# Per-chunk state-update matmuls of the HGRN2 mixer: 64-row operands in place of a zero-padded key buffer, with a new layout of the products in PSUM

A Trainium2 kernel in raw Bass, reviewed for correctness before it was run.

## The reference

~~~python
import jax, jax.numpy as jnp
from jax import lax
import numpy as np
D_MODEL = 1024
BATCH = 1
SEQ = 2048
DEPTH = 1
A_HEADS = 4
A_DK = 128
A_DV = 128
A_QK = A_HEADS * A_DK
A_WIDTH = A_HEADS * A_DV
CHUNK = 64
B_HEADS = 8
B_KV_HEADS = 2
B_HEAD_DIM = 64
B_GROUP = B_HEADS // B_KV_HEADS
B_WIDTH = B_HEADS * B_HEAD_DIM
B_KV = B_KV_HEADS * B_HEAD_DIM
WINDOW = 128
BLOCK = 128
MIX_WIDTH = A_WIDTH + B_WIDTH
D_FF = -(-8 * D_MODEL // (3 * 256)) * 256
EPS = 1e-6
IN_SIZES = (A_QK, A_QK, A_WIDTH, A_WIDTH, B_WIDTH, B_KV, B_KV)
IN_COLS = sum(IN_SIZES)
SPLITS = tuple(int(s) for s in np.cumsum(IN_SIZES)[:-1])
kernel_name = 'hymba_hgrn2_swa_sink_alibi_block'
def rmsnorm(x, g):
    xf = x.astype(jnp.float32)
    y = xf * lax.rsqrt(jnp.mean(xf * xf, axis=-1, keepdims=True) + EPS)
    return (y * g.astype(jnp.float32)).astype(x.dtype)
def hgrn2_mixer(q, f_logit, i, g, lb, norm_g):
    bsz, s, _ = q.shape
    n = s // CHUNK
    f32 = jnp.float32
    qf = jax.nn.silu(q.astype(f32))
    forget = lb + (1.0 - lb) * jax.nn.sigmoid(f_logit.astype(f32))
    key = 1.0 - forget
    log_f = jnp.log(forget)
    def chunks(t, d):
        return t.reshape(bsz, n, CHUNK, A_HEADS, d).transpose(0, 3, 1, 2, 4)
    q_c = chunks(qf, A_DK)
    k_c = chunks(key, A_DK)
    v_c = chunks(i.astype(f32), A_DV)
    b = jnp.cumsum(chunks(log_f, A_DK), axis=3)
    b_last = b[:, :, :, -1:, :]
    q_dec = q_c * jnp.exp(b)
    k_intra = k_c * jnp.exp(-b)
    k_state = k_c * jnp.exp(b_last - b)
    causal = jnp.tril(jnp.ones((CHUNK, CHUNK), dtype=bool))
    a = jnp.where(causal, jnp.einsum('bhnck,bhnsk->bhncs', q_dec, k_intra), 0.0)
    o_intra = jnp.einsum('bhncs,bhnsv->bhncv', a, v_c)
    upd = jnp.einsum('bhnsk,bhnsv->bhnkv', k_state, v_c)
    decay = jnp.exp(b_last[:, :, :, 0, :])
    def step(state, inp):
        dec, u = inp
        return dec[..., None] * state + u, state
    s0 = jnp.zeros((bsz, A_HEADS, A_DK, A_DV), f32)
    _, s_prev = lax.scan(step, s0, (jnp.moveaxis(decay, 2, 0), jnp.moveaxis(upd, 2, 0)))
    s_prev = jnp.moveaxis(s_prev, 0, 2)
    o = o_intra + jnp.einsum('bhnck,bhnkv->bhncv', q_dec, s_prev)
    o = o.transpose(0, 2, 3, 1, 4).reshape(bsz, s, A_HEADS, A_DV)
    o = o * lax.rsqrt(jnp.mean(o * o, axis=-1, keepdims=True) + EPS)
    o = o.reshape(bsz, s, A_WIDTH) * norm_g.astype(f32) * jax.nn.silu(g.astype(f32))
    return o.astype(q.dtype)
def alibi_slopes():
    return jnp.exp2(-(8.0 / B_HEADS) * jnp.arange(1, B_HEADS + 1, dtype=jnp.float32))
def swa_sink_attention(q, k, v, sinks, norm_g):
    bsz, s, _ = q.shape
    nb = s // BLOCK
    f32 = jnp.float32
    qb = q.reshape(bsz, nb, BLOCK, B_KV_HEADS, B_GROUP, B_HEAD_DIM)
    kb = k.reshape(bsz, nb, BLOCK, B_KV_HEADS, B_HEAD_DIM)
    vb = v.reshape(bsz, nb, BLOCK, B_KV_HEADS, B_HEAD_DIM)
    def with_prev(t):
        prev = jnp.pad(t, ((0, 0), (1, 0), (0, 0), (0, 0), (0, 0)))[:, :-1]
        return jnp.concatenate([prev, t], axis=2)
    kk = with_prev(kb)
    vv = with_prev(vb)
    scores = jnp.einsum('bnqhgd,bnshd->bnhgqs', qb, kk).astype(f32) * (B_HEAD_DIM ** -0.5)
    qi = jnp.arange(BLOCK)[:, None]
    kj = jnp.arange(2 * BLOCK)[None, :]
    dist = qi + BLOCK - kj
    key_pos = jnp.arange(nb)[:, None] * BLOCK - BLOCK + kj
    valid = ((dist >= 0) & (dist < WINDOW))[None] & (key_pos >= 0)[:, None, :]
    slopes = alibi_slopes().reshape(B_KV_HEADS, B_GROUP)
    scores = scores - slopes[:, :, None, None] * dist.astype(f32)
    scores = jnp.where(valid[None, :, None, None], scores, -jnp.inf)
    sink = sinks.astype(f32).reshape(B_KV_HEADS, B_GROUP)[None, None, :, :, None, None]
    m = jnp.maximum(jnp.max(scores, axis=-1, keepdims=True), sink)
    p = jnp.exp(scores - m)
    p = p / (jnp.sum(p, axis=-1, keepdims=True) + jnp.exp(sink - m))
    o = jnp.einsum('bnhgqs,bnshd->bnqhgd', p, vv.astype(f32))
    o = o.reshape(bsz, s, B_WIDTH)
    return rmsnorm(o, norm_g).astype(q.dtype)
def setup_inputs(seed: int = 0) -> dict:
    key = jax.random.key(seed)
    ks = jax.random.split(key, 13)
    f32 = jnp.float32
    nrm = lambda k, shape, scale: jax.random.normal(k, shape, f32) * scale
    return {
        'x': jax.random.normal(ks[0], (BATCH, SEQ, D_MODEL), f32),
        'ln1_g': 1.0 + nrm(ks[1], (DEPTH, D_MODEL), 0.02),
        'w_in': nrm(ks[2], (DEPTH, D_MODEL, IN_COLS), D_MODEL ** -0.5),
        'lb_logits': nrm(ks[3], (DEPTH + 1, A_QK), 0.1),
        'hgrn_norm_g': 1.0 + nrm(ks[4], (DEPTH, A_WIDTH), 0.02),
        'attn_sinks': nrm(ks[5], (DEPTH, B_HEADS), 0.5),
        'attn_norm_g': 1.0 + nrm(ks[6], (DEPTH, B_WIDTH), 0.02),
        'w_out': nrm(ks[7], (DEPTH, MIX_WIDTH, D_MODEL), MIX_WIDTH ** -0.5),
        'ln2_g': 1.0 + nrm(ks[8], (DEPTH, D_MODEL), 0.02),
        'w_gate': nrm(ks[9], (DEPTH, D_MODEL, D_FF), D_MODEL ** -0.5),
        'w_up': nrm(ks[10], (DEPTH, D_MODEL, D_FF), D_MODEL ** -0.5),
        'w_down': nrm(ks[11], (DEPTH, D_FF, D_MODEL), D_FF ** -0.5),
        'final_g': 1.0 + nrm(ks[12], (D_MODEL,), 0.02),
    }
def reference(x, ln1_g, w_in, lb_logits, hgrn_norm_g, attn_sinks, attn_norm_g, w_out, ln2_g, w_gate, w_up, w_down, final_g):
    lower_bounds = jnp.cumsum(jax.nn.softmax(lb_logits.astype(jnp.float32), axis=0), axis=0)
    h = x
    for l in range(DEPTH):
        u = rmsnorm(h, ln1_g[l])
        proj = u @ w_in[l]
        a_q, a_f, a_i, a_g, b_q, b_k, b_v = jnp.split(proj, SPLITS, axis=-1)
        y_a = hgrn2_mixer(a_q, a_f, a_i, a_g, lower_bounds[l], hgrn_norm_g[l])
        y_b = swa_sink_attention(b_q, b_k, b_v, attn_sinks[l], attn_norm_g[l])
        h = h + jnp.concatenate([y_a, y_b], axis=-1) @ w_out[l]
        u = rmsnorm(h, ln2_g[l])
        h = h + (jax.nn.silu(u @ w_gate[l]) * (u @ w_up[l])) @ w_down[l]
    return rmsnorm(h, final_g)
_drawn_inputs = setup_inputs
def setup_inputs(seed=0):
    import zlib
    import numpy as np
    out = dict(_drawn_inputs(seed))
    spreads = {}
    factors = {'lb_logits': 8.0,
     'hgrn_norm_g': 8.0,
     'attn_sinks': 3.336,
     'attn_norm_g': 4.602,
     'ln2_g': 4.975,
     'final_g': 2.888}
    for name, (base, spread) in spreads.items():
        noise = np.random.default_rng([zlib.crc32(name.encode()), seed]).standard_normal(out[name].shape)
        drawn = base * np.exp(spread * noise) if base else spread * noise
        out[name] = __import__('jax').numpy.asarray(drawn.astype(out[name].dtype))
    for name, factor in factors.items():
        out[name] = (out[name] * factor).astype(out[name].dtype)
    return out
~~~

## The kernel before

This version passed the check below.

Parts that the change does not touch are left out, as marked.

~~~python
from contextlib import ExitStack
import concourse.bass as bass
from concourse import mybir
F32 = mybir.dt.float32
F32R = mybir.dt.float32r
I32 = mybir.dt.int32
ALU = mybir.AluOpType
ACT = mybir.ActivationFunctionType
AX_X = mybir.AxisListType.X
P = 128
T = 512
TB = T // P
CHUNK = 64
NCH = T // CHUNK
HEADS = 4
KV = 2
PAIRS = 4
BLOCK = 128
EPS = 1e-6
MASKED = -1e30
STEPS = PAIRS * TB
IN_GROUPS = 22
K_SLOT, V_SLOT = 0, 2
Q_SLOT = (1, 3, 8, 13)
F_SLOT = (4, 9, 14, 18)
SPLIT = 7
OUT_A = 22
A_UNITS = 4
A_KS = ((0, 1), (2, 4), (5, 6), (3, 7))
A_PLAN = {22: (0, 1), 23: (2,), 24: (4, 5), 25: (6,), 26: (7, 3)}
A_LAST = (1, 4, 6, 3)
XT_SLOT = 19
SLOTS = 27
SCORE, PROBS, P_TURN, PV = 2, 3, 4, 5
BV_TURN = 3
SWA_SUM, SWA_MUL = 21, 22
KEY_PRODUCTS, V_TURN, KEYS, UPDATE, OUTPUT, NORM_SUM, NORM_MUL = 2, 3, 3, 4, 5, 6, 7
PREP_PART = 3
FINAL_SUM, FINAL_TURN = 0, 2
# ... lines 40 to 61 left out
def block_program(nc, x, ln1_g, w_in, lb_logits, hgrn_norm_g, attn_sinks, attn_norm_g, w_out, ln2_g,
                  w_gate, w_up, w_down, final_g, out):
    S, D = x.shape[1], x.shape[2]
    FF = w_gate.shape[2]
    NSB = S // T
    KD = D // P
    KF = FF // P
    CS = D // P
    assert S % T == 0 and KD == 8 and KF % 2 == 0 and TB == CS // 2
    DOWN_PARTS = [min(8, KF - k) for k in range(0, KF, 8)]
    ND = len(DOWN_PARTS)
    OUT_B = OUT_A + A_UNITS
    FFN0 = OUT_B + CS - 4
    DOWN0 = FFN0 + 2 * KF
    UNITS = DOWN0 + CS * ND
    assert DOWN_PARTS[1] == 8
    assert UNITS % 2 == 0 and DOWN0 % 2 == 0 and FFN0 % 2 == 0 and (2 * ND) % 2 == 0
    UH = UNITS // 2
    GROUPS = DOWN0
    DPARTS = CS * ND
    x_t = x.rearrange("o (n p) d -> (o n) p d", p=P)
    x_half = x.rearrange("o (n p) (h d) -> (o n) h p d", p=P, h=2)
    out_t = out.rearrange("o (n p) d -> (o n) p d", p=P)
    w_in_k = w_in.rearrange("o (k p) n -> (o p) k n", p=P)
    w_out_k = w_out.rearrange("o (k p) n -> (o p) k n", p=P)
    w_gate_k = w_gate.rearrange("o (k p) n -> (o p) k n", p=P)
    w_up_k = w_up.rearrange("o (k p) n -> (o p) k n", p=P)
    w_down_k = w_down.rearrange("o (k p) n -> (o p) k n", p=P)
    with ExitStack() as ctx:
        def sb(name, shape, dt=F32):
            return ctx.enter_context(nc.sbuf_tensor(name, shape, dt))
        def sem(name):
            return ctx.enter_context(nc.semaphore(name))
        def sems(name, n):
            return [sem(f"{name}{i}") for i in range(n)]
        h = sb("h", [P, KD, T])
        uhi = sb("uhi", [P, KD, T], F32R)
        ulo = sb("ulo", [P, KD, T], F32R)
        raw = [sb(f"raw{i}", [P, 8, P]) for i in range(2)]
        whi = [sb(f"whi{i}", [P, 8, P], F32R) for i in range(2)]
        wlo = [sb(f"wlo{i}", [P, 8, P], F32R) for i in range(2)]
        xs = [sb(f"xs{i}", [P, D]) for i in range(2)]
        os_ = [sb(f"os{i}", [P, D]) for i in range(2)]
        keyz = sb("keyz", [P, KV, 2, T + BLOCK])
        vals = sb("vals", [P, TB + 1, KV * 64])
        kstz = sb("kstz", [P, TB, 2, P])
        g1row = sb("g1row", [P, D])
        state = sb("state", [P, HEADS, P])
        gu = [sb(f"gu{i}", [P, T]) for i in range(2)]
        dist = sb("dist", [P, 2 * BLOCK])
        dist0 = sb("dist0", [P, 2 * BLOCK])
        ident = sb("ident", [P, P])
        ones = sb("ones", [P, P])
        causal = sb("causal", [P, P])
        g2 = sb("g2", [P, KD]); gf = sb("gf", [P, KD])
        ga = sb("ga", [P, HEADS]); gb = sb("gb", [P, PAIRS])
        lbl = sb("lbl", [P, 2, HEADS]); lbs = sb("lbs", [P, 4, HEADS])
        f_mul = sb("f_mul", [P, HEADS]); f_add = sb("f_add", [P, HEADS])
        sinks = sb("sinks", [P, 8]); nsinks = sb("nsinks", [P, 8])
        epst = sb("epst", [P, 1])
        xss = sb("xss", [P, 1]); xnrm = sb("xnrm", [P, 1]); xrn = sb("xrn", [P, 1])
        nrm = sb("nrm", [P, TB]); rnrm = sb("rnrm", [P, TB])
        hnrm = sb("hnrm", [P, TB]); hrnrm = sb("hrnrm", [P, TB])
        snrm = sb("snrm", [P, TB]); srnrm = sb("srnrm", [P, TB])
        mx = sb("mx", [P, 2]); nm = sb("nm", [P, 2, 2]); nms = sb("nms", [P, 2])
        es = sb("es", [P, 2]); rs = sb("rs", [P, 2, 2]); den = sb("den", [P, 2]); rd = sb("rd", [P, 2])
        act_at = nc.sbuf_base
        act_at = (act_at + 31) // 32 * 32
        ctx.enter_context(nc.sbuf_tensor("arena", [P, 2 * KF, T], F32))
        ahi = nc.alloc_sbuf_tensor_at("ahi", [P, KF, T], F32R, offset=act_at)
        alo = nc.alloc_sbuf_tensor_at("alo", [P, KF, T], F32R, offset=act_at + KF * T * 4)
        yhi, ylo = ahi, alo
        free_tiles = [act_at + 4 * T * k for k in list(range(KD, KF)) + list(range(KF + KD, 2 * KF))]
        if len(free_tiles) < 28:
            extra = ctx.enter_context(nc.sbuf_tensor("extra", [P, 28 - len(free_tiles), T], F32))
            base = nc.sbuf_base - 4 * T * (28 - len(free_tiles))
            free_tiles += [base + 4 * T * k for k in range(28 - len(free_tiles))]
        def tile(name, shape=(P, T)):
            return nc.alloc_sbuf_tensor_at(name, list(shape), F32, offset=free_tiles.pop(0))
        forget, key, cuminv, gateq, ivT, iv, sqo = (
            tile(n) for n in ("forget", "key", "cuminv", "gateq", "ivT", "iv", "sqo"))
        kstate = forget
        amask = tile("amask", (P, TB, P))
# ... lines 145 to 160 left out
        M = [ctx.enter_context(nc.psum_tensor(f"M{i}", [P, T], F32)) for i in range(4)]
        X = [ctx.enter_context(nc.psum_tensor(f"X{i}", [P, T], F32)) for i in range(4)]
        LAST_BANKS = (X[2:4], M[2:4], M[0:2], X[0:2])
        s_par = sem("s_par")
        s_idn = sem("s_idn")
        s_ini = sem("s_ini")
        s_ini2 = sem("s_ini2")
        s_ini3 = sem("s_ini3")
# ... lines 169 to 238 left out
        s_ktr = sem("s_ktr")
        s_kz = sem("s_kz")
        s_a = sem("s_a")
        s_am = sem("s_am")
# ... lines 243 to 245 left out
        s_o = sem("s_o")
        s_sq = sem("s_sq")
        s_y1 = sem("s_y1")
        s_asum = sem("s_asum")
        s_aroot = sem("s_aroot")
        s_arr = sem("s_arr")
        s_amul = sem("s_amul")
        s_ya = sem("s_ya")
        s_yahi = sem("s_yahi")
        s_yalo = sem("s_yalo")
        s_h = sem("s_h")
        s_hsq = sem("s_hsq")
        s_hacc = sem("s_hacc")
        s_gate = sems("s_gate", 2)
        s_up = sems("s_up", 2)
        s_silu = sems("s_silu", 2)
        s_prod = sems("s_prod", 2)
        s_ahi = sems("s_ahi", 2)
        s_alo = sems("s_alo", 2)
        s_h2 = sems("s_h2", 2)
        s_h2sq = sems("s_h2sq", 2)
        s_h2acc = sems("s_h2acc", 2)
        s_fin = sems("s_fin", 2)
        s_ftr = sem("s_ftr")
        s_osa = sem("s_osa")
        s_osb = sem("s_osb")
        INI, DST = 10, 4
        block = ctx.enter_context(nc.Block())
        def wait_group_read(eng, it, slot):
            a, part = head_part(slot)
            if slot == K_SLOT:
                eng.wait_ge(s_k, it * 4 + 4)
            elif slot == V_SLOT:
                eng.wait_ge(s_bvT, it + 1)
            elif slot in Q_SLOT:
                eng.wait_ge(s_q, it * PAIRS + Q_SLOT.index(slot) + 1)
            else:
                eng.wait_ge((s_tf, s_qs, s_iv, s_gs)[part], it * HEADS + a + 1)
        def wait_unit_used(eng, it, n):
            eng.wait_ge(s_group, it * GROUPS + n - 1)
        def over_superblocks(eng, prologue, body):
            prologue()
            if NSB > 1:
                with eng.Fori(0, NSB - 1) as it:
                    body(it, False)
            body(NSB - 1, True)
        @block.sync
        def _(sp):
            sp.dma_start(g1row[:, :], ln1_g[0, :].partition_broadcast(P)).then_inc(s_g1, 16)
            def load(it, s, k, src, nb=8, dst=None):
                if not is_first(it * UH + k):
                    sp.wait_ge(s_lo[s], it * UH + k)
                sp.dma_start(raw[s][:, 0:nb, :] if dst is None else dst, src).then_inc(s_raw[s], 16)
# ... lines 299 to 314 left out
            for dst, src in ((g2, ln2_g), (ga, hgrn_norm_g), (gb, attn_norm_g)):
                sp.dma_start(dst[:, :], src.rearrange("o (k p) -> p (o k)", p=P),
                             allow_slow_non_contiguous=True).then_inc(s_par, 16)
            sp.dma_start(gf[:, :], final_g.rearrange("(k p) -> p k", p=P),
                         allow_slow_non_contiguous=True).then_inc(s_par, 16)
            for l in range(2):
                sp.dma_start(lbl[:, l, :], lb_logits[l, :].rearrange("(k p) -> p k", p=P),
                             allow_slow_non_contiguous=True).then_inc(s_par, 16)
            sp.dma_start(sinks[:, :], attn_sinks[0, :].partition_broadcast(P)).then_inc(s_par, 16)
            def prologue():
# ... lines 325 to 328 left out
            def body(it, final):
# ... lines 330 to 344 left out
                with sp.Fori(0, CS // 2) as cc:
# ... lines 346 to 349 left out
                    for m in range(2 * ND):
                        half, part = divmod(m, ND)
                        k0, nb = 8 * part, DOWN_PARTS[part]
                        load(it, m % 2, cc * ND + DOWN0 // 2 + m // 2,
# ... lines 354 to 358 left out
        def _(pe):
            mm, tr = nc.tensor.matmul, nc.tensor.transpose
            def product(bank, s, hi, lo, kb, first, last):
                mm(bank, whi[s][:, kb, :], hi, start=first, stop=False)
                mm(bank, whi[s][:, kb, :], lo, start=False, stop=False)
                return mm(bank, wlo[s][:, kb, :], hi, start=False, stop=last)
            def spread(bank, factors, done):
                for b in range(TB):
                    last = mm(bank[:, b * P:(b + 1) * P], factors[:, b:b + 1].broadcast_to([P, P]), ident[:, :],
                              start=True, stop=True)
                last.then_inc(done, 1)
            def sums_spread(bank, squares, done):
                mm(bank[:, :], ones[:, :], squares, start=True, stop=True).then_inc(done, 1)
            def sums(bank, squares, done):
                for b in range(TB):
                    last = mm(bank[:, b:b + 1], squares[:, b * P:(b + 1) * P], ones[:, 0:1], start=True, stop=True)
                last.then_inc(done, 1)
            def prep(it, b, tile=xs[1]):
# ... lines 377 to 396 left out
            def out_a(it, k, first, last_k):
                n = [k in ks for ks in A_KS].index(True)
                unit = OUT_A + n
                kk = A_KS[n].index(k)
# ... lines 401 to 419 left out
            def scores(it, i):
                p, b = divmod(i, TB)
                if i == 0:
                    pe.wait_ge(s_k, it * 4 + 4)
# ... lines 424 to 427 left out
                for par in range(2):
                    last = mm(X[0][:, par * 2 * BLOCK:(par + 1) * 2 * BLOCK], qT[p][:, b * P:(b + 1) * P],
                              keyz[:, p // 2, par, b * P:b * P + 2 * BLOCK], start=True, stop=True)
                last.then_inc(s_score, 1)
            def p_turn(it, i):
# ... lines 433 to 440 left out
            def pv(it, i):
                p, b = divmod(i, TB)
                g = p // 2
                pe.wait_ge(s_pT, it * STEPS + i + 1)
                if b == 0 and p:
                    pe.wait_ge(s_oT, it * PAIRS + p)
                for par in range(2):
                    for kb in range(2):
                        last = mm(M[3][64 * par:64 * par + 64, b * P:(b + 1) * P],
                                  vals[:, b + kb, 64 * g:64 * g + 64],
                                  pT[i % 2][:, (2 * par + kb) * P:(2 * par + kb + 1) * P],
# ... lines 452 to 454 left out
                pe.wait_ge(s_iv, it * HEADS + a + 1)
                if a:
                    pe.wait_ge(s_ya, it * HEADS + a)
                else:
                    pe.wait_ge(s_osb, it * TB + 1)
                for b in range(TB):
                    last = tr(X[3][:, b * P:(b + 1) * P], ivT[:, b * P:(b + 1) * P], ident[:, :])
                last.then_inc(s_ivtr, 1)
            def keys(it, a):
                pe.wait_ge(s_key, it * HEADS + a + 1)
                pe.wait_ge(s_qdec, it * HEADS + a + 1)
                if a:
                    pe.wait_ge(s_y1, it * HEADS + a)
                else:
                    pe.wait_ge(s_osa, it * TB + 1)
                for b in range(TB):
                    last = mm(X[2][:, b * P:(b + 1) * P], key[:, b * P:(b + 1) * P],
                              qdec[a % 2][:, b * P:(b + 1) * P], start=True, stop=True)
                last.then_inc(s_a, 1)
            def key_turn(it, a):
                pe.wait_ge(s_kst, it * HEADS + a + 1)
                pe.wait_ge(s_ivt, it * HEADS + a + 1)
                for b in range(TB):
                    last = tr(X[3][:, b * P:(b + 1) * P], kstate[:, b * P:(b + 1) * P], ident[:, :])
                last.then_inc(s_ktr, 1)
            def update(it, a):
                pe.wait_ge(s_kz, it * 2 * HEADS + 2 * a + 2)
                pe.wait_ge(s_am, it * HEADS + a + 1)
                for half in range(2):
                    for n in range(4):
                        b, c = divmod(4 * half + n, 2)
                        last = mm(X[2 + half][:, n * P:(n + 1) * P], kstz[:, b, c, :], iv[:, b * P:(b + 1) * P],
                                  start=True, stop=True)
                    last.then_inc(s_upd, 1)
            def output(it, a):
                pe.wait_ge(s_st, it * NCH * HEADS + NCH * a + 4)
                for b in range(TB):
                    mm(X[2][:, b * P:(b + 1) * P], iv[:, b * P:(b + 1) * P], amask[:, b, :],
                       start=(b == 0), stop=False, skip_group_check=True)
                for n in range(NCH):
                    if n > 4:
                        pe.wait_ge(s_st, it * NCH * HEADS + NCH * a + n)
                    before = state[:, a, :] if n == 0 else st[(n - 1) // 4][:, (n - 1) % 4, :]
                    last = mm(X[2][:, n * CHUNK:(n + 1) * CHUNK], before,
                              qdec[a % 2][:, n * CHUNK:(n + 1) * CHUNK],
                              start=False, stop=(n == NCH - 1), skip_group_check=True)
                last.then_inc(s_o, 1)
            def head_sum(it, a):
                pe.wait_ge(s_sq, it * HEADS + a + 1)
                pe.wait_ge(s_st, it * NCH * HEADS + NCH * a + NCH)
                sums(X[3], sqo, s_asum)
            def head_mul(it, a):
                pe.wait_ge(s_arr, it * HEADS + a + 1)
                spread(X[3], hrnrm, s_amul)
            def x_turn(it, j):
                half, b = divmod(j, TB)
                pe.wait_ge(s_xh[b], it * 32 + 16 * half + 16)
                if j:
                    pe.wait_ge(s_xT, it * 2 * TB + j)
# ... lines 514 to 629 left out
            def prologue():
                pe.wait_ge(s_idn, 3)
                for b in range(TB):
                    prep(0, b, first_x[b])
                pe.wait_ge(s_ini, INI)
                slots(0, 0, SPLIT)
            over_superblocks(pe, prologue, body)
        @block.scalar
        def _(act):
            A = nc.scalar.activation
# ... lines 640 to 642 left out
            def make_hi(it, s, k, nb=8):
                act.wait_ge(s_raw[s], it * (UH * 16) + k * 16 + 16)
                A(whi[s][:, 0:nb, :], raw[s][:, 0:nb, :], ACT.Copy).then_inc(s_hi[s], 1)
            def prep(it, b, src=xs[0], dump=xdump):
                if is_first(it):
# ... lines 648 to 655 left out
            def first_hi(b):
                for half in range(2):
                    act.wait_ge(s_ptr0, 2 * b + half + 1)
                    A(uhi[:, 4 * half:4 * half + 4, b * P:(b + 1) * P],
                      X[2 + half][:, :].rearrange("p (c t) -> p c t", c=4), ACT.Copy).then_inc(s_xuhi, 1)
            def head_group(it, a, part, bank):
                if part == 0:
                    if a:
                        act.wait_ge(s_ktr, it * HEADS + a)
                    A(forget[:, :], bank, ACT.Tanh, scale=0.5).then_inc(s_tf, 1)
                if part == 1:
                    if a:
                        act.wait_ge(s_qdec, it * HEADS + a)
                    A(gateq[:, :], bank, ACT.Tanh, scale=0.5).then_inc(s_tq, 1)
                if part == 2:
                    if a:
                        act.wait_ge(s_ivtr, it * HEADS + a)
                    A(ivT[:, :], bank, ACT.Copy).then_inc(s_iv, 1)
                if part == 3:
                    if a >= 2:
                        act.wait_ge(s_yalo, it * HEADS + a - 1)
                    A(gate[a % 2][:, :], bank, ACT.Tanh, scale=0.5).then_inc(s_tg, 1)
            def iv_turn(it, a):
                act.wait_ge(s_ivtr, it * HEADS + a + 1)
                if a:
                    act.wait_ge(s_o, it * HEADS + a)
                A(iv[:, :], X[3][:, :], ACT.Copy).then_inc(s_ivt, 1)
            def key_turn(it, a):
                act.wait_ge(s_ktr, it * HEADS + a + 1)
                if a:
                    act.wait_ge(s_upd, it * 2 * HEADS + 2 * a)
                for c in range(2):
                    r = slice(64 * c, 64 * c + 64)
                    A(kstz[r, :, c, :], X[3][r, :].rearrange("p (b k) -> p b k", b=TB),
                      ACT.Copy).then_inc(s_kz, 1)
            def output(it, a):
                act.wait_ge(s_o, it * HEADS + a + 1)
                if a:
                    act.wait_ge(s_asum, it * HEADS + a)
                A(sqo[:, :], X[2][:, :], ACT.Square).then_inc(s_sq, 1)
            def head_sum(it, a):
                act.wait_ge(s_asum, it * HEADS + a + 1)
                if a:
                    act.wait_ge(s_arr, it * HEADS + a)
                A(hnrm[:, :], X[3][:, 0:TB], ACT.Sqrt, scale=1.0 / P, bias=epst[:, 0:1]).then_inc(s_aroot, 1)
            def head_mul(it, a):
                act.wait_ge(s_ya, it * HEADS + a + 1)
                A(yhi[:, a, :], gate[a % 2][:, :], ACT.Copy).then_inc(s_yahi, 1)
            def scores(it, i):
                w = i % 2
                act.wait_ge(s_nms, it * STEPS + i + 1)
                if i:
                    act.wait_ge(s_den, it * STEPS + i)
                for par in range(2):
                    half = pr[w][:, par * 256:(par + 1) * 256]
                    A(half, half, ACT.Exp, scale=0.125, bias=nm[:, w, par:par + 1],
                      accum_out=rs[:, w, par:par + 1])
                A(es[:, :], nms[:, :], ACT.Exp).then_inc(s_exp, 1)
            def p_turn(it, i):
                act.wait_ge(s_ptr, it * STEPS + i + 1)
                if i >= 2:
                    act.wait_ge(s_pv, it * STEPS + i - 1)
                A(pT[i % 2][:, :], X[1][:, :], ACT.Copy).then_inc(s_pT, 1)
            def pv(it, i):
                if i % TB == TB - 1:
# ... lines 721 to 723 left out
            def swa_hi(it, p):
                act.wait_ge(s_yb, it * PAIRS + p + 1)
                A(yhi[:, HEADS + p, :], oT[p][:, :], ACT.Copy).then_inc(s_ybhi, 1)
            def x_turn(it, j):
                half, b = divmod(j, TB)
                act.wait_ge(s_xtr, it * 2 * TB + j + 1)
                A(h[:, 4 * half:4 * half + 4, b * P:(b + 1) * P],
                  X[0][:, :].rearrange("p (c t) -> p c t", c=4), ACT.Copy).then_inc(s_xT, 1)
            def final_sum(it):
                act.wait_ge(s_nsum, it * 2 + 2)
                act.wait_ge(s_rroot, it * 2 + 1)
                A(nrm[:, :], X[1][:, 0:TB], ACT.Sqrt, scale=1.0 / D, bias=epst[:, 0:1]).then_inc(s_root, 1)
            def final_turn(it, b, banks):
                act.wait_ge(s_rroot, it * 2 + 2)
                act.wait_ge(s_ftr, it * 2 * TB + 2 * b + 1)
                act.wait_ge(s_out[b % 2], it * 32 + 16 * (b // 2) + 16)
                A(os_[b % 2][:, 0:D // 2], banks[0][:, :], ACT.Copy, scale=rnrm[:, b:b + 1]).then_inc(s_osa, 1)
            def store(it, b):
                act.wait_ge(s_osa, it * TB + b + 2)
# ... lines 743 to 745 left out
            def slots(it, first, end, former=None):
                for slot in range(first, end):
# ... lines 748 to 757 left out
                    if slot == V_SLOT:
                        A(ivT[:, :], bank, ACT.Copy).then_inc(s_bvT, 1)
                    if slot == BV_TURN:
                        act.wait_ge(s_vtr, it + 1)
                        act.wait_ge(s_vcar, it + 1)
                        A(vals[:, 1:TB + 1, :], X[1][:, :].rearrange("p (b k) -> p b k", b=TB),
                          ACT.Copy).then_inc(s_vals, 1)
                    if slot in Q_SLOT:
                        A(qT[Q_SLOT.index(slot)][:, :], bank, ACT.Copy).then_inc(s_q, 1)
                    a, part = head_part(slot)
                    if a is not None:
# ... lines 769 to 797 left out
            def out_b(it):
                wait_unit_used(act, it, OUT_B + 1)
                make_hi(it, (OUT_B + 1) % 2, (OUT_B + 1) // 2)
                for c in range(CS):
# ... lines 802 to 805 left out
                    act.wait_ge(s_h, it * KD + c + 1)
                    A(uhi[:, c, :], h[:, c, :], ACT.Copy, scale=g2[:, c:c + 1]).then_inc(s_uhi, 1)
                    if c >= 2:
                        act.wait_ge(s_hacc, it * KD + c - 1)
# ... lines 810 to 856 left out
            def prologue():
# ... lines 858 to 865 left out
                first_hi(TB - 1)
                act.wait_ge(s_ini, INI)
                act.wait_ge(s_ini2, 3)
                A(lbs[:, 0:2, :], lbs[:, 2:4, :], ACT.Exp).then_inc(s_ini3, 1)
# ... lines 870 to 872 left out
        def _(dve):
            V = nc.vector
# ... lines 875 to 926 left out
            def scores(it, i):
                p, b = divmod(i, TB)
                w = i % 2
                dve.wait_ge(s_score, it * STEPS + i + 1)
# ... lines 931 to 935 left out
                for par in range(2):
                    slope = 2.0 ** -(2 * p + par + 1)
                    half = slice(par * 256, (par + 1) * 256)
                    last = V.scalar_tensor_tensor(out=pr[w][:, half], in0=d[:, :], scalar=8.0 * slope,
                                                  in1=X[0][:, half], op0=ALU.mult, op1=ALU.add)
# ... lines 941 to 950 left out
            def head_group(it, a, part, bank):
                n = it * HEADS + a
                w = a % 2
                if part == 0:
# ... lines 955 to 960 left out
                    for c in range(NCH):
                        r = slice(c * CHUNK, (c + 1) * CHUNK)
                        last = V.tensor_tensor_scan(cum[w][:, r], forget[:, r], ones[:, 0:CHUNK], 1.0, ALU.mult, ALU.mult)
                    last.then_inc(s_cum, 1)
                if part == 1:
# ... lines 966 to 973 left out
                if part in (1, 2):
                    half = slice((part - 1) * (T // 2), part * (T // 2))
                    dve.wait_ge(s_cum, n + 1)
                    if a:
# ... lines 978 to 981 left out
                    V.scalar_tensor_tensor(out=gate[w][:, :], in0=gate[w][:, :], scalar=1.0, in1=bank,
                                           op0=ALU.add, op1=ALU.mult).then_inc(s_gs, 1)
            def keys(it, a):
                n = it * HEADS + a
                dve.wait_ge(s_a, n + 1)
                if a:
                    dve.wait_ge(s_o, n)
                V.tensor_tensor(amask[:, :, :].bitcast(I32),
                                X[2][:, :].rearrange("p (b c) -> p b c", b=TB).bitcast(I32),
                                causal[:, :].bitcast(I32).rearrange("p (o c) -> p o c", o=1)
                                .broadcast_to([P, TB, P]), ALU.bitwise_and).then_inc(s_am, 1)
            def update(it, a):
                n = it * HEADS + a
                s0 = it * (NCH * HEADS) + NCH * a
                if a:
                    dve.wait_ge(s_scar, n)
                    dve.wait_ge(s_o, n)
                for c in range(NCH):
                    if c % 4 == 0:
                        dve.wait_ge(s_upd, it * 2 * HEADS + 2 * a + c // 4 + 1)
                    before = state[:, a, :] if c == 0 else st[(c - 1) // 4][:, (c - 1) % 4, :]
                    if c:
                        dve.wait_ge(s_st, s0 + c)
                    last_token = (c + 1) * CHUNK - 1
                    V.scalar_tensor_tensor(out=st[c // 4][:, c % 4, :], in0=before,
                                           scalar=cum[a % 2][:, last_token:last_token + 1],
                                           in1=X[2 + c // 4][:, (c % 4) * P:(c % 4 + 1) * P],
                                           op0=ALU.mult, op1=ALU.add).then_inc(s_st, 1)
            def output(it, a):
                n = it * HEADS + a
                dve.wait_ge(s_sq, n + 1)
                dve.wait_ge(s_gs, n + 1)
                V.scalar_tensor_tensor(out=gate[a % 2][:, :], in0=X[2][:, :], scalar=ga[:, a:a + 1],
                                       in1=gate[a % 2][:, :], op0=ALU.mult, op1=ALU.mult).then_inc(s_y1, 1)
            def head_sum(it, a):
                n = it * HEADS + a
                dve.wait_ge(s_aroot, n + 1)
                if a:
                    dve.wait_ge(s_amul, n)
                V.reciprocal(hrnrm[:, :], hnrm[:, :]).then_inc(s_arr, 1)
            def head_mul(it, a):
                n = it * HEADS + a
                dve.wait_ge(s_amul, n + 1)
                dve.wait_ge(s_y1, n + 1)
                V.tensor_tensor(gate[a % 2][:, :], gate[a % 2][:, :], X[3][:, :], ALU.mult).then_inc(s_ya, 1)
            def head_lo(it, a):
                dve.wait_ge(s_yahi, it * HEADS + a + 1)
                V.tensor_tensor(ylo[:, a, :], gate[a % 2][:, :], yhi[:, a, :].bitcast(F32),
                                ALU.subtract).then_inc(s_yalo, 1)
            def swa_mul(it, p):
                dve.wait_ge(s_osq, it * PAIRS + p + 1)
                V.scalar_tensor_tensor(out=oT[p][:, :], in0=oT[p][:, :], scalar=gb[:, p:p + 1],
                                       in1=X[1][:, :], op0=ALU.mult, op1=ALU.mult).then_inc(s_yb, 1)
# ... lines 1035 to 1196 left out
            def prologue():
                for b in range(TB):
                    prep(0, b, first_x[b], first_x[b])
                    if b:
                        prep_split(0, b - 1)
                    if b < 2:
                        make_lo(0, b, 0)
                prep_split(0, TB - 1)
                dve.wait_ge(s_ini, INI)
                dve.wait_ge(s_dst, DST)
                parameters()
                slots(0, 0, SPLIT)
            dve.wait_ge(s_g1, 16)
            over_superblocks(dve, prologue, body)
        @block.gpsimd
        def _(pool):
            G = nc.gpsimd
            for s in s_h2acc:
                pool.sem_inc(s, 1)
            G.memset(ident[:, :], 0.0).then_inc(s_idn, 1)
            G.memset(epst[:, :], EPS).then_inc(s_idn, 1)
            pool.wait_ge(s_idn, 2)
            G.affine_select(out=ident[:, :], in_=ident[:, :], compare_op=ALU.not_equal, fill=1.0, base=0,
                            pattern=[[-1, P]], channel_multiplier=1).then_inc(s_idn, 1)
            G.memset(ones[:, :], 1.0).then_inc(s_ini, 1)
            G.memset(keyz[:, :, :, :], 0.0).then_inc(s_ini, 1)
            G.memset(vals[:, :, :], 0.0).then_inc(s_ini, 1)
            G.memset(kstz[:, :, :, :], 0.0).then_inc(s_ini, 1)
            G.memset(state[:, :, :], 0.0).then_inc(s_ini, 1)
            G.memset(causal[:, :], -1.0).then_inc(s_ini, 1)
            G.iota(dist[:, :].bitcast(I32), [[1, 2 * BLOCK]], base=-BLOCK, channel_multiplier=-1).then_inc(s_ini, 1)
            pool.wait_ge(s_ini, 7)
            G.affine_select(out=causal[:, :], in_=causal[:, :], compare_op=ALU.is_ge, fill=0.0, base=0,
                            pattern=[[1, P]], channel_multiplier=-1).then_inc(s_ini, 1)
            G.tensor_copy(dist0[:, :], dist[:, :].bitcast(I32)).then_inc(s_ini, 1)
            pool.wait_ge(s_ini, 9)
            G.memset(causal[0:CHUNK, CHUNK:P], 0.0).then_inc(s_ini, 1)
            G.affine_select(out=dist0[:, :], in_=dist0[:, :], compare_op=ALU.is_ge, fill=MASKED, base=BLOCK,
                            pattern=[[-1, 2 * BLOCK]], channel_multiplier=1).then_inc(s_dst, 1)
            pool.wait_ge(s_dst, 1)
            G.affine_select(out=dist[:, :], in_=dist0[:, :], compare_op=ALU.is_ge, fill=MASKED, base=-1,
                            pattern=[[1, 2 * BLOCK]], channel_multiplier=-1).then_inc(s_dst, 1)
            pool.wait_ge(s_dst, 2)
            G.tensor_copy(dist0[:, BLOCK:2 * BLOCK], dist[:, BLOCK:2 * BLOCK]).then_inc(s_dst, 1)
            G.memset(dist0[:, 0:BLOCK], MASKED).then_inc(s_dst, 1)
            pool.wait_ge(s_dst, 4)
            pool.wait_ge(s_ini, 10)
            def copy(out, in_):
                return G.tensor_tensor(out, in_, ones[:, 0:1].broadcast_to(list(in_.shape)), ALU.mult)
            keys_all = keyz[:, :, :, :].rearrange("p g r t -> p (g r) t")
            def key_steps(it, a):
                n = it * HEADS + a
                pool.wait_ge(s_f, n + 1)
                if a:
                    pool.wait_ge(s_a, n)
                G.tensor_tensor(key[:, :], ones[:, 0:1].broadcast_to([P, T]), forget[:, :],
                                ALU.subtract).then_inc(s_key0, 1)
                pool.wait_ge(s_key0, n + 1)
                pool.wait_ge(s_inv, 2 * n + 2)
                G.tensor_tensor(key[:, :], key[:, :], cuminv[:, :], ALU.mult).then_inc(s_key, 1)
                pool.wait_ge(s_key, n + 1)
                ends = cum[a % 2][:, :].rearrange("p (c t) -> p c t", c=NCH)[:, :, CHUNK - 1:CHUNK]
                G.tensor_tensor(kstate[:, :].rearrange("p (c t) -> p c t", c=NCH),
                                key[:, :].rearrange("p (c t) -> p c t", c=NCH),
                                ends.broadcast_to([P, NCH, CHUNK]), ALU.mult).then_inc(s_kst, 1)
            def normalise(it, i):
                pool.wait_ge(s_rd, it * STEPS + i + 1)
                halves = pr[i % 2][:, :].rearrange("p (h k) -> p h k", h=2)
                G.tensor_tensor(halves, halves, rd[:, :].rearrange("p (h o) -> p h o", o=1)
                                .broadcast_to([P, 2, 2 * BLOCK]), ALU.mult).then_inc(s_prob, 1)
                if i == (PAIRS - 1) * TB + 1:
                    pool.wait_ge(s_bias, it * STEPS + i)
                    copy(dist0[:, :], dist[:, :]).then_inc(s_dist, 1)
            def carry_state(it, a):
                n = it * HEADS + a
                pool.wait_ge(s_o, n + 1)
                pool.wait_ge(s_st, it * (NCH * HEADS) + NCH * (a + 1))
                copy(state[:, a, :], st[1][:, 3, :]).then_inc(s_scar, 1)
            def slots(it, first, end):
                for slot in range(first, end):
                    if slot == 0:
                        if not is_first(it):
                            pool.wait_ge(s_score, it * STEPS)
                        copy(keys_all[:, :, 0:BLOCK], keys_all[:, :, T:T + BLOCK]).then_inc(s_kcar, 1)
                        if not is_first(it):
                            pool.wait_ge(s_pv, it * STEPS)
                        copy(vals[:, 0, :], vals[:, TB, :]).then_inc(s_vcar, 1)
                    i = step_at(slot, PROBS)
# ... lines 1285 to 1291 left out
                    if i is not None and i % TB == TB - 1 and i >= TB:
                        p = i // TB
                        pool.wait_ge(s_osq, it * PAIRS + p + 1)
                        if p >= 2:
                            pool.wait_ge(s_oacc, it * (PAIRS - 1) + p - 1)
                        G.tensor_tensor(qT[0][:, :], qT[0][:, :], qT[p][:, :], ALU.add).then_inc(s_oacc, 1)
            acc = sacc[:, 0:T]
            def body(it, final):
                slots(it, SPLIT, SLOTS)
                for c in range(KD):
                    pool.wait_ge(s_hsq, it * KD + c + 1)
                    if c == 0:
                        pool.wait_ge(s_out[0], it * 32 + 16)
                        copy(acc, sqs[0][:, :]).then_inc(s_hacc, 1)
                    else:
                        pool.wait_ge(s_hacc, it * KD + c)
                        G.tensor_tensor(acc, acc, sqs[c % 2][:, :], ALU.add).then_inc(s_hacc, 1)
                for c in range(KD):
                    pool.wait_ge(s_h2sq[c % 2], it * (KD // 2) + c // 2 + 1)
                    if c == 0:
                        pool.wait_ge(s_nsum, it * 2 + 1)
                        copy(acc, sqs[0][:, :]).then_inc(s_h2acc[0], 1)
                    else:
                        pool.wait_ge(s_h2acc[(c - 1) % 2], it * (KD // 2) + (c - 1) // 2 + 2)
                        G.tensor_tensor(acc, acc, sqs[c % 2][:, :], ALU.add).then_inc(s_h2acc[c % 2], 1)
                if not final:
                    slots(it + 1, 0, SPLIT)
            over_superblocks(pool, lambda: slots(0, 0, SPLIT), body)
_INS = ['x', 'ln1_g', 'w_in', 'lb_logits', 'hgrn_norm_g', 'attn_sinks', 'attn_norm_g', 'w_out', 'ln2_g', 'w_gate',
        'w_up', 'w_down', 'final_g']
def kernel(**inputs):
# ... lines 1323 to 1328 left out
    for name in _INS:
        a = _np.ascontiguousarray(inputs[name])
        arrays[f"in_{name}_dram"] = a
        args.append(nc.dram_tensor(f"in_{name}_dram", a.shape, _mybir.dt.from_np(a.dtype), kind="ExternalInput").ap())
    shape = inputs["x"].shape
    args.append(nc.dram_tensor("out_0_dram", shape, _mybir.dt.float32, kind="ExternalOutput").ap())
# ... lines 1335 to 1338 left out
~~~

## The change

The per-chunk state update used a key buffer padded with zeros so that each 64-token chunk could be contracted over all 128 partitions. The new code stores the turned keys once in `kst`, contracts each chunk over its own 64 rows, and sends the lower and upper row halves to different PSUM banks so that both row tiles can run side by side. This halves the key buffer, removes its memset, and replaces two ScalarE copies per head with one. The semaphore totals for `s_kz` and `s_ini` and the VectorE read index follow the new layout.

~~~diff
--- before.py
+++ after.py
@@ -103,9 +103,9 @@
         xs = [sb(f"xs{i}", [P, D]) for i in range(2)]
         os_ = [sb(f"os{i}", [P, D]) for i in range(2)]
         keyz = sb("keyz", [P, KV, 2, T + BLOCK])
         vals = sb("vals", [P, TB + 1, KV * 64])
-        kstz = sb("kstz", [P, TB, 2, P])
+        kst = sb("kst", [P, TB, P])
         g1row = sb("g1row", [P, D])
         state = sb("state", [P, HEADS, P])
         gu = [sb(f"gu{i}", [P, T]) for i in range(2)]
         dist = sb("dist", [P, 2 * BLOCK])
@@ -268,9 +268,9 @@
         s_fin = sems("s_fin", 2)
         s_ftr = sem("s_ftr")
         s_osa = sem("s_osa")
         s_osb = sem("s_osb")
-        INI, DST = 10, 4
+        INI, DST = 9, 4
         block = ctx.enter_context(nc.Block())
         def wait_group_read(eng, it, slot):
             a, part = head_part(slot)
             if slot == K_SLOT:
@@ -477,15 +477,16 @@
                 for b in range(TB):
                     last = tr(X[3][:, b * P:(b + 1) * P], kstate[:, b * P:(b + 1) * P], ident[:, :])
                 last.then_inc(s_ktr, 1)
             def update(it, a):
-                pe.wait_ge(s_kz, it * 2 * HEADS + 2 * a + 2)
+                pe.wait_ge(s_kz, it * HEADS + a + 1)
                 pe.wait_ge(s_am, it * HEADS + a + 1)
                 for half in range(2):
-                    for n in range(4):
-                        b, c = divmod(4 * half + n, 2)
-                        last = mm(X[2 + half][:, n * P:(n + 1) * P], kstz[:, b, c, :], iv[:, b * P:(b + 1) * P],
-                                  start=True, stop=True)
+                    for b in range(2 * half, 2 * half + 2):
+                        for c in range(2):
+                            rows = slice(CHUNK * c, CHUNK * c + CHUNK)
+                            last = mm(X[2 + c][:, b * P:(b + 1) * P], kst[rows, b, :], iv[rows, b * P:(b + 1) * P],
+                                      start=True, stop=True)
                     last.then_inc(s_upd, 1)
             def output(it, a):
                 pe.wait_ge(s_st, it * NCH * HEADS + NCH * a + 4)
                 for b in range(TB):
@@ -683,12 +684,9 @@
             def key_turn(it, a):
                 act.wait_ge(s_ktr, it * HEADS + a + 1)
                 if a:
                     act.wait_ge(s_upd, it * 2 * HEADS + 2 * a)
-                for c in range(2):
-                    r = slice(64 * c, 64 * c + 64)
-                    A(kstz[r, :, c, :], X[3][r, :].rearrange("p (b k) -> p b k", b=TB),
-                      ACT.Copy).then_inc(s_kz, 1)
+                A(kst[:, :, :], X[3][:, :].rearrange("p (b k) -> p b k", b=TB), ACT.Copy).then_inc(s_kz, 1)
             def output(it, a):
                 act.wait_ge(s_o, it * HEADS + a + 1)
                 if a:
                     act.wait_ge(s_asum, it * HEADS + a)
@@ -1004,9 +1002,9 @@
                         dve.wait_ge(s_st, s0 + c)
                     last_token = (c + 1) * CHUNK - 1
                     V.scalar_tensor_tensor(out=st[c // 4][:, c % 4, :], in0=before,
                                            scalar=cum[a % 2][:, last_token:last_token + 1],
-                                           in1=X[2 + c // 4][:, (c % 4) * P:(c % 4 + 1) * P],
+                                           in1=X[2 + c % 2][:, (c // 2) * P:(c // 2 + 1) * P],
                                            op0=ALU.mult, op1=ALU.add).then_inc(s_st, 1)
             def output(it, a):
                 n = it * HEADS + a
                 dve.wait_ge(s_sq, n + 1)
@@ -1220,17 +1218,16 @@
                             pattern=[[-1, P]], channel_multiplier=1).then_inc(s_idn, 1)
             G.memset(ones[:, :], 1.0).then_inc(s_ini, 1)
             G.memset(keyz[:, :, :, :], 0.0).then_inc(s_ini, 1)
             G.memset(vals[:, :, :], 0.0).then_inc(s_ini, 1)
-            G.memset(kstz[:, :, :, :], 0.0).then_inc(s_ini, 1)
             G.memset(state[:, :, :], 0.0).then_inc(s_ini, 1)
             G.memset(causal[:, :], -1.0).then_inc(s_ini, 1)
             G.iota(dist[:, :].bitcast(I32), [[1, 2 * BLOCK]], base=-BLOCK, channel_multiplier=-1).then_inc(s_ini, 1)
-            pool.wait_ge(s_ini, 7)
+            pool.wait_ge(s_ini, 6)
             G.affine_select(out=causal[:, :], in_=causal[:, :], compare_op=ALU.is_ge, fill=0.0, base=0,
                             pattern=[[1, P]], channel_multiplier=-1).then_inc(s_ini, 1)
             G.tensor_copy(dist0[:, :], dist[:, :].bitcast(I32)).then_inc(s_ini, 1)
-            pool.wait_ge(s_ini, 9)
+            pool.wait_ge(s_ini, 8)
             G.memset(causal[0:CHUNK, CHUNK:P], 0.0).then_inc(s_ini, 1)
             G.affine_select(out=dist0[:, :], in_=dist0[:, :], compare_op=ALU.is_ge, fill=MASKED, base=BLOCK,
                             pattern=[[-1, 2 * BLOCK]], channel_multiplier=1).then_inc(s_dst, 1)
             pool.wait_ge(s_dst, 1)
@@ -1239,9 +1236,9 @@
             pool.wait_ge(s_dst, 2)
             G.tensor_copy(dist0[:, BLOCK:2 * BLOCK], dist[:, BLOCK:2 * BLOCK]).then_inc(s_dst, 1)
             G.memset(dist0[:, 0:BLOCK], MASKED).then_inc(s_dst, 1)
             pool.wait_ge(s_dst, 4)
-            pool.wait_ge(s_ini, 10)
+            pool.wait_ge(s_ini, 9)
             def copy(out, in_):
                 return G.tensor_tensor(out, in_, ones[:, 0:1].broadcast_to(list(in_.shape)), ALU.mult)
             keys_all = keyz[:, :, :, :].rearrange("p g r t -> p (g r) t")
             def key_steps(it, a):
~~~

## The check

The check is the build for the chip, then a run in the instruction-level simulator with its race detector on. The run must end, and the outputs must be finite and agree with the reference within bounds. The ways it can end:

A. it passes
B. a data race: two accesses to the same memory (SBUF, PSUM or DRAM) that nothing orders, a PSUM bank conflict among them
C. a semaphore race: a wait that different increments can meet, or an increment or clear that is not ordered with a wait and can change what the wait sees
D. deadlock or hang: instructions wait on each other for ever, whether the build finds the cycle, the simulator stops, or the run times out
E. NaN or inf turns up in an output or on the way
F. wrong values: finite, but they differ from the reference by more than the check allows
G. a read of memory that was never written or still holds another tile's data, or an access out of bounds
H. the build refuses the kernel: no space, an operand or instruction that the hardware rules do not allow, or a check of the builder such as low-precision accumulation
I. the chip stops the program with an error

## The review, before the run

**Arithmetic and layout.** Chunk `2*b + c` is the product of `kst[rows, b, :]` and `iv[rows, b*P:...]` with `rows` starting at 64c. It lands in `X[2 + c]` at column block b. VectorE reads `X[2 + c % 2]` at block `c // 2`, which is the same place, so the values are right if the order holds. Both matmul operands start at partition 0 or at partition 64, which are legal row tiles. The two row tiles write different banks, so they do not collide with each other. Every product is a single `start=True, stop=True` group, so no partial sum is lost.

**`s_kz`.** There is one increment per head now, and PE waits for `it * HEADS + a + 1`. This is safe. The ACT copy fills all of `kst`, so nothing unwritten is read and the dropped memset is not missed.

**Reuse of `kst`.** ACT waits `s_upd >= it*2*HEADS + 2*a`, so both halves of the previous head have finished. This is safe.

**`s_ini`.** Ones, keyz, vals, state, causal and iota make 6. The select and the copy make 8, and the last causal memset makes 9. `INI = 9` and the pool waits 6, 8 and 9 agree.

**First writes of `update`.** `s_am` closes VectorE's read of X[2], and `s_kz` closes ACT's read of X[3]. This is safe.

**X[2] and X[3] between PE and VectorE.** This deserves the least trust. The old layout put chunks 0–3 in X[2] and chunks 4–7 in X[3], and two waits rest on that split. Neither wait was changed.

1. Inside `update`, take it=0, a=0. The first half (b=0,1) now writes blocks 0 and 1 of both banks, then raises `s_upd` to 1. VectorE's `if c % 4 == 0` wait asks for `s_upd >= 1` at c=0. It then reads `X[2][:, 0:128]`. PE waits for nothing and goes straight on with b=2, writing `X[2][:, 256:384]` and `X[3][:, 256:384]`. The bytes differ, but the bank and all four quadrants are the same. The Trainium skill's PSUM page says that a TensorE write and a VectorE access to one bank and quadrant at the same time raise a collision even at disjoint columns. Before, VectorE read X[2] while PE wrote X[3].

2. Between `update` and `output`, PE waits `s_st >= it*NCH*HEADS + NCH*a + 4`, which is 4 here. It then writes all of X[2] with the four `amask` matmuls. Four steps used to mean that X[2] was drained. Now chunk 4 sits in `X[2][:, 256:384]` and chunk 6 in `X[2][:, 384:512]`, and both are read after `s_st` reaches 4. The b=2 and b=3 matmuls of `output` overwrite those bytes. The later `if n > 4` waits come after those writes. To drain X[2], PE would have to wait for chunk 6, which means `s_st >= 7`. A slot of projection work may separate the two in time, but no shown wait there orders them.

X[3] is protected on the way out, because `head_sum` waits for `NCH*a + NCH`.

**Hang.** The number of `s_upd` and `s_st` increments is unchanged, and no wait asks for more than arrives. There is no new cycle.

**Build.** SBUF use falls, and operand shapes match: [64,128] by [64,128] into [128,128]. The ACT copy has equal [P,TB,P] views.

**Numerics.** The removed terms were products with zeros, so the sums should not change beyond rounding. Wrong values would come only from the overwritten chunks 4 and 6, and the race detector should report the unordered accesses first.

Chances: A 3%, B 91%, C 1%, D 1%, E 0.5%, F 2%, G 0.5%, H 0.8%, I 0.2%.

Forecast: B

## The result

The version failed with a data race.

~~~text
PsumBankConflict: PSUM bank conflict (core 0): DVE READ(X2) and the earlier PE WRITE(X2) both use PSUM bank 6, partitions 0-31, and nothing orders them: the earlier instruction is PE instruction #321 and engine DVE is only synchronized with PE instructions through #318. Two engines may not access one 2048-byte PSUM bank within the same 32-partition quadrant at the same time, reads included and whether or not their bytes overlap (here partitions 0-127 on PE and 0-127 on DVE): the bank is one single-ported RAM per partition and the hardware does not arbitrate. On trn2 the NEFF runs to completion and NRT reports TRAINIUM_NC_ERROR_TYPE_PSUM_COLLISION (NRT_EXEC_COMPLETED_WITH_ERR, code 1004), a colliding read can return corrupted data and a colliding Activation or DVE write is mostly dropped; measured for every pairing of a PE write, an Activation read or write and a DVE read or write in one block, clean across quadrants and across banks. Order the two with a semaphore wait, or put them on different banks. (neuron-cc's scheduler fences such pairs, in a pass concourse does not run; Tile serializes the accesses to each PSUM bank.)
Prior Instruction I-919 :  PE Matmult out=[dt.float32@X2_set+384:[[512, 128], [1, 128]]] in=[dt.float32@iv_56_set+384:[[512, 64], [1, 128]], dt.float32@kst_set+384:[[512, 64], [1, 128]]] start_tensor_calc=True stop_tensor_calc=True tile_size=(64, 128) tile_position=(0, 0) 
Current Instruction I-6020 : DVE TensorScalarPtr wait:S[s_upd]>=R[DVE_tmp_6017] out=[dt.float32@st0_77_set:[[512, 128], [1, 128]]] in=[dt.float32@state_set:[[512, 128], [1, 128]], dt.float32@cum0_59_set+63:[[512, 128], [1, 1]], dt.float32@X2_set:[[512, 128], [1, 128]]] op0=AluOpType.mult reverse0=False op1=AluOpType.add reverse1=False apply_transpose=False is_tensor_scalar_addr=False is_scalar_tensor_tensor=True is_tensor_tensor_scan=False negate_second_output=False  update:S[s_st]++1
~~~

## The repair

A later version passed the same check. Against the failing version:

~~~diff
--- before.py
+++ after.py
@@ -474,33 +474,30 @@
             def key_turn(it, a):
                 pe.wait_ge(s_kst, it * HEADS + a + 1)
                 pe.wait_ge(s_ivt, it * HEADS + a + 1)
                 for b in range(TB):
                     last = tr(X[3][:, b * P:(b + 1) * P], kstate[:, b * P:(b + 1) * P], ident[:, :])
                 last.then_inc(s_ktr, 1)
             def update(it, a):
                 pe.wait_ge(s_kz, it * HEADS + a + 1)
                 pe.wait_ge(s_am, it * HEADS + a + 1)
-                for half in range(2):
-                    for b in range(2 * half, 2 * half + 2):
-                        for c in range(2):
-                            rows = slice(CHUNK * c, CHUNK * c + CHUNK)
-                            last = mm(X[2 + c][:, b * P:(b + 1) * P], kst[rows, b, :], iv[rows, b * P:(b + 1) * P],
-                                      start=True, stop=True)
-                    last.then_inc(s_upd, 1)
+                for b in range(TB):
+                    for c in range(2):
+                        rows = slice(CHUNK * c, CHUNK * c + CHUNK)
+                        last = mm(X[2 + c][:, b * P:(b + 1) * P], kst[rows, b, :], iv[rows, b * P:(b + 1) * P],
+                                  start=True, stop=True)
+                last.then_inc(s_upd, 1)
             def output(it, a):
-                pe.wait_ge(s_st, it * NCH * HEADS + NCH * a + 4)
+                pe.wait_ge(s_st, it * NCH * HEADS + NCH * a + NCH - 1)
                 for b in range(TB):
                     mm(X[2][:, b * P:(b + 1) * P], iv[:, b * P:(b + 1) * P], amask[:, b, :],
                        start=(b == 0), stop=False, skip_group_check=True)
                 for n in range(NCH):
-                    if n > 4:
-                        pe.wait_ge(s_st, it * NCH * HEADS + NCH * a + n)
                     before = state[:, a, :] if n == 0 else st[(n - 1) // 4][:, (n - 1) % 4, :]
                     last = mm(X[2][:, n * CHUNK:(n + 1) * CHUNK], before,
                               qdec[a % 2][:, n * CHUNK:(n + 1) * CHUNK],
                               start=False, stop=(n == NCH - 1), skip_group_check=True)
                 last.then_inc(s_o, 1)
             def head_sum(it, a):
                 pe.wait_ge(s_sq, it * HEADS + a + 1)
                 pe.wait_ge(s_st, it * NCH * HEADS + NCH * a + NCH)
                 sums(X[3], sqo, s_asum)
@@ -678,19 +675,19 @@
                     A(gate[a % 2][:, :], bank, ACT.Tanh, scale=0.5).then_inc(s_tg, 1)
             def iv_turn(it, a):
                 act.wait_ge(s_ivtr, it * HEADS + a + 1)
                 if a:
                     act.wait_ge(s_o, it * HEADS + a)
                 A(iv[:, :], X[3][:, :], ACT.Copy).then_inc(s_ivt, 1)
             def key_turn(it, a):
                 act.wait_ge(s_ktr, it * HEADS + a + 1)
                 if a:
-                    act.wait_ge(s_upd, it * 2 * HEADS + 2 * a)
+                    act.wait_ge(s_upd, it * HEADS + a)
                 A(kst[:, :, :], X[3][:, :].rearrange("p (b k) -> p b k", b=TB), ACT.Copy).then_inc(s_kz, 1)
             def output(it, a):
                 act.wait_ge(s_o, it * HEADS + a + 1)
                 if a:
                     act.wait_ge(s_asum, it * HEADS + a)
                 A(sqo[:, :], X[2][:, :], ACT.Square).then_inc(s_sq, 1)
             def head_sum(it, a):
                 act.wait_ge(s_asum, it * HEADS + a + 1)
                 if a:
@@ -988,21 +985,20 @@
                                 X[2][:, :].rearrange("p (b c) -> p b c", b=TB).bitcast(I32),
                                 causal[:, :].bitcast(I32).rearrange("p (o c) -> p o c", o=1)
                                 .broadcast_to([P, TB, P]), ALU.bitwise_and).then_inc(s_am, 1)
             def update(it, a):
                 n = it * HEADS + a
                 s0 = it * (NCH * HEADS) + NCH * a
                 if a:
                     dve.wait_ge(s_scar, n)
                     dve.wait_ge(s_o, n)
+                dve.wait_ge(s_upd, n + 1)
                 for c in range(NCH):
-                    if c % 4 == 0:
-                        dve.wait_ge(s_upd, it * 2 * HEADS + 2 * a + c // 4 + 1)
                     before = state[:, a, :] if c == 0 else st[(c - 1) // 4][:, (c - 1) % 4, :]
                     if c:
                         dve.wait_ge(s_st, s0 + c)
                     last_token = (c + 1) * CHUNK - 1
                     V.scalar_tensor_tensor(out=st[c // 4][:, c % 4, :], in0=before,
                                            scalar=cum[a % 2][:, last_token:last_token + 1],
                                            in1=X[2 + c % 2][:, (c // 2) * P:(c // 2 + 1) * P],
                                            op0=ALU.mult, op1=ALU.add).then_inc(s_st, 1)
             def output(it, a):
~~~

## Which parts matter

Each of these was run through the same check:

- the repair without its part at lines 496 to 497 (from `if n > 4:`) of the failing version: passed the check
- only the part of the repair at lines 483 to 491 (from `for half in range(2):`) of the failing version: deadlocked ("DeadlockException: Deadlock detected! / simulate(): machine quiescent with 41 timeline(s) still parked — deadlock: /   core 0 I-137: parked on SemWait { wait: SyncWait { sync_type: semaphore, id: 119, ant_name: Some("s_lo1"), wait_mode: sem_ge_reg, wait_value: None, wait_reg: Some("SP_tmp_132") }, receive_overhead_ns: 0 }")
- the repair without its part at lines 687 to 687 (from `act.wait_ge(s_upd, it * 2 * HEADS + 2 * a)`) of the failing version: deadlocked ("DeadlockException: Deadlock detected! / simulate(): machine quiescent with 8 timeline(s) still parked — deadlock: /   core 0 I-1194: parked on SemWait { wait: SyncWait { sync_type: semaphore, id: 186, ant_name: Some("s_kz"), wait_mode: sem_ge_reg, wait_value: None, wait_reg: Some("PE_tmp_1085") }, receive_overhead_ns: 12 }")
- the repair without its part at lines 997 to 999 (from `for c in range(NCH):`) of the failing version: deadlocked ("DeadlockException: Deadlock detected! / simulate(): machine quiescent with 41 timeline(s) still parked — deadlock: /   core 0 I-137: parked on SemWait { wait: SyncWait { sync_type: semaphore, id: 119, ant_name: Some("s_lo1"), wait_mode: sem_ge_reg, wait_value: None, wait_reg: Some("SP_tmp_132") }, receive_overhead_ns: 0 }")
- only the part of the repair at lines 496 to 497 (from `if n > 4:`) of the failing version: failed with a data race, as before
- only the part of the repair at lines 687 to 687 (from `act.wait_ge(s_upd, it * 2 * HEADS + 2 * a)`) of the failing version: failed with a data race, as before

## Why

The fault is that the change moved the products to other banks and left the handshakes for the old banks in place.

In the old code chunks 0–3 went to X[2] and chunks 4–7 to X[3]. The first `s_upd` increment meant that PE had left X[2]. VectorE could read X[2] while PE wrote X[3].

The new line `last = mm(X[2 + c][:, b * P:(b + 1) * P], kst[rows, b, :], ...` sends even chunks to X[2] and odd chunks to X[3]. Each half of the loop now writes both banks, but `last.then_inc(s_upd, 1)` still fires after each half. VectorE still starts chunk 0 after the first increment, through `if c % 4 == 0:`.

The message fits this count. The eight matmuls run b0c0, b0c1, b1c0, b1c1, b2c0, b2c1, b3c0, b3c1, and the fourth makes the first increment.

- The prior instruction writes `X2_set+384` from `kst_set+384` at `tile_position=(0, 0)`, which is b=3, c=0.
- That is three places after b1c1, and #321 is three after #318, the last PE instruction VectorE is synchronised with.
- The current instruction reads `X2_set` at column 0 with `state_set` and `cum0_59_set+63`, which is chunk 0 of head 0.

The bytes are disjoint, columns 384–511 against 0–127, but bank and quadrants are the same. By the same order b2c0 is unordered too, and so is the chunk 1 read of X[3] against the later odd matmuls. Why the tool printed b3c0 rather than b2c0 is not shown.

A second stale wait is `pe.wait_ge(s_st, it * NCH * HEADS + NCH * a + 4)` in `output`. After four steps VectorE has still to read chunks 4 and 6 from X[2] blocks 2 and 3, and the `amask` matmuls write those blocks. The failing run stopped before reaching this.

**What the repair does.**

- Lines 483–491 make one increment per head, after the eighth matmul, and raise the `s_st` wait to `NCH - 1` = 7. Chunk 6, the last reader of X[2], is the seventh step, so 7 is exactly enough. Chunk 7 reads X[3], which `output` does not write.
- Lines 997–999 become one wait, `dve.wait_ge(s_upd, n + 1)`, before any read. Together these give a real order, so they cure the fault.
- Line 687 rescales ACT's wait to one increment per head. It follows from the new count and does not touch the race.
- Lines 496–497 are tidying. A wait for 7 already covers n = 5, 6 and 7, and the repair without that part passed.

The partial runs agree.

- With 483–491 alone, and likewise with 997–999 left out, VectorE in head 0 at c=4 waits for `s_upd >= 2` with one increment made. PE's next increment belongs to head 1, behind head 0's `output`, which waits for `s_st >= 7`. VectorE stands at 4. The parked SP wait on `s_lo1` is downstream.
- With 687 left out, ACT in `key_turn` for head 1 waits for `s_upd >= 2`. Only head 1's `update` makes the second, and there PE waits on `s_kz`, which that `key_turn` raises.
- With 687 alone, or 496–497 alone, the race stayed.

Not settled: the single increment and the raised `s_st` wait were never run apart, since both lie in 483–491. That the `+ 4` wait alone would fail is inferred from the printed lines, since other PE waits between `update` and `output` may be among those left out, and was not run.

## On a chip

Yes, where the accesses overlap in time: the Trainium skill's PSUM page reports that a TensorE write and a VectorE read in one bank and quadrant raise PSUM_COLLISION even on disjoint columns, end with status 1004 and mostly give the reader wrong data. From the code, the stale `s_st` wait could also let `output` overwrite chunks 4 and 6 before VectorE reads them. Neither was run on a chip.

## The review in hindsight

The forecast was right, and the first place named is the reported one. The deciding step was: "The old layout put chunks 0–3 in X[2] and chunks 4–7 in X[3], and two waits rest on that split. Neither wait was changed." From there the review followed the first `s_upd` increment to VectorE's chunk 0 read and to PE's unhindered next half, and judged the pair by bank and quadrant rather than by bytes. Its example pair was b=2; the tool printed b=3 of the same half.

The second place was worked out with the right number, `s_st >= 7`, which is the repair's `NCH - 1`. No run isolates it.

One flaw: "Wrong values would come only from the overwritten chunks 4 and 6" is too narrow for a chip. By the PSUM page cited in the same review, the colliding read in `update` can return wrong data as well. This did not affect the forecast.

## What to carry to other kernels

When a change redistributes results over PSUM banks, list every wait whose count stood for "this bank is finished", on the producer and the consumer side, and recompute each from the new order. Disjoint columns do not separate two engines: order them by bank and quadrant. When the number of increments per trip changes, rescale every waiter on that semaphore in the same edit; two of the partial repairs here turned the race into a deadlock by leaving one waiter on the old count.
